# A change to a kernel

A Trainium2 kernel in Tile for eight cores. Each change is traced through the code before it is run; then its result is given, and at the end why.

## The inputs

From the reference program:

~~~python
D_MODEL = 1024
BATCH = 1
SEQ = 512
DEPTH = 1
SB_HEADS = 16
SB_HEAD_DIM = 64
SB_WIDTH = SB_HEADS * SB_HEAD_DIM
CONV_CHANNELS = D_MODEL
CONV_WIDTH = 31
D_FF = 2816
Q_BLOCK = 128
N_SUBLAYERS = 3
N_MOD = 3
MACARON_WEIGHT = 0.5
DEEPNORM_ALPHA = (2.0 * DEPTH) ** 0.25
DEEPNORM_BETA = (8.0 * DEPTH) ** -0.25
LN_EPS = 1e-5
IN_SPLITS = (SB_WIDTH, SB_WIDTH, SB_WIDTH, CONV_CHANNELS, CONV_CHANNELS, D_MODEL, D_MODEL)
IN_WIDTH = sum(IN_SPLITS)
kernel_name = "hybrid_stickbreak_conformer_macaron_deepnorm_adaln"
_first_inputs = setup_float32
~~~

The reference program's inputs, by name, type and shape, before any split over the cores:

~~~text
x: bfloat16 [1, 512, 1024]
c: bfloat16 [1, 1024]
w_ada: bfloat16 [1, 1024, 9216]
b_ada: bfloat16 [1, 9216]
ffn1_w_gu: bfloat16 [1, 1024, 5632]
ffn1_w_down: bfloat16 [1, 2816, 1024]
ln1_g: bfloat16 [1, 1024]
ln1_b: bfloat16 [1, 1024]
w_in: bfloat16 [1, 1024, 7168]
w_sb_out: bfloat16 [1, 1024, 1024]
conv_w: bfloat16 [1, 31, 1024]
conv_b: bfloat16 [1, 1024]
conv_ln_g: bfloat16 [1, 1024]
conv_ln_b: bfloat16 [1, 1024]
w_conv_out: bfloat16 [1, 1024, 1024]
w_out: bfloat16 [1, 1024, 1024]
ln2_g: bfloat16 [1, 1024]
ln2_b: bfloat16 [1, 1024]
ffn2_w_gu: bfloat16 [1, 1024, 5632]
ffn2_w_down: bfloat16 [1, 2816, 1024]
ln3_g: bfloat16 [1, 1024]
ln3_b: bfloat16 [1, 1024]
~~~

## The kernel

This version passes the check below.

~~~python
from concourse import mybir
import concourse.bass as bass
F32 = mybir.dt.float32
BF = mybir.dt.bfloat16
I32 = mybir.dt.int32
ACT = mybir.ActivationFunctionType
ALU = mybir.AluOpType
RG = [list(range(8))]
ALPHA = 2.0 ** 0.25
EPS = 1e-5
C = 256
NC = 2
COLS8 = ("core_a", "core_b", "hbm")
MMB = 4
ATB = 4
def input_shard_spec():
    return {
        "c": (None, COLS8),
        "w_ada": (None, COLS8, None),
        "ffn1_w_down": (None, COLS8, None),
        "ffn2_w_down": (None, COLS8, None),
        "conv_w": (None, None, COLS8),
        "conv_b": (None, COLS8),
    }
def kernel(tc, ins, outs):
    nc = tc.nc
    out = outs[0]
    with (
        tc.sbuf_pool(name="wts", bufs=1) as wp,
        tc.sbuf_pool(name="big", bufs=1) as bp,
        tc.sbuf_pool(name="tmp", bufs=2) as tp,
        tc.psum_pool(name="ps", bufs=4) as pp,
    ):
        G(nc, tc, ins, out, wp, bp, tp, pp).run()
def advance(g, n=1):
    for _ in range(n):
        next(g, None)
def drain(g):
    for _ in g:
        pass
def weave(main, *sides):
    for i, _ in enumerate(main):
        for at, g, n in sides:
            if at == i:
                advance(g, n)
def mix(*turns):
    left = [[g, n] for g, n in turns]
    while any(n for _, n in left):
        for t in left:
            if t[1]:
                advance(t[0])
                t[1] -= 1
class G:
    def __init__(self, nc, tc, ins, out, wp, bp, tp, pp):
        self.nc, self.tc, self.ins, self.out = nc, tc, ins, out
        self.wp, self.bp, self.tp, self.pp = wp, bp, tp, pp
        self.trig = {}
    def mm(self, shape, dt=F32):
        return self.pp.tile(shape, dt, name="mm", tag="mm", bufs=MMB)
    def att(self, shape, dt=F32):
        return self.pp.tile(shape, dt, name="att", tag="att", bufs=ATB)
    def bc(self, ap2, n):
        return ap2.unsqueeze(2).to_broadcast([ap2.shape[0], ap2.shape[1], n])
    def run(self):
        tc, bp = self.tc, self.bp
        recv = {}
        def rt(name, shape, dt=BF):
            recv[name] = bp.tile(shape, dt, name=name)
        rt("mA", [128, 8, 16], F32)
        rt("mB", [128, 8, 24], F32)
        rt("mC", [128, 8, 32], F32)
        for c in range(NC):
            rt(f"rs{c}", [128, 2, 8, 128])
            rt(f"u2{c}", [128, 8, 8, 32])
            rt(f"ca{c}", [128, 8, 32])
            rt(f"gt{c}", [128, 8, 64])
            rt(f"at{c}", [128, 8, 32])
        bufs = [t[:] for t in recv.values()]
        recv = {n: t[:].rearrange("p r b t -> p r (b t)") if n[0] == "u" else t[:] for n, t in recv.items()}
        for c in range(NC):
            rs, u = recv.pop(f"rs{c}"), recv[f"u2{c}"]
            recv[f"u3{c}"] = u
            for h in range(2):
                recv[f"rs1{c}{h}"] = recv[f"rs2{c}{h}"] = rs[:, h]
                recv[f"o{c}{h}"] = u[64 * h : 64 * h + 64]
        names = list(recv)
        with tc.collective(replica_groups=RG, shared_outs=bufs, sems=len(names)) as cc:
            self.cc = cc
            self.recv = recv
            self.sem = dict(zip(names, cc.sems))
            E = mybir.EngineType
            with tc.manual_schedule(engines={E.PE, E.Activation, E.DVE, E.Pool, E.SP}):
                self.body()
    def send(self, name, src, pattern, a2a):
        dst = self.recv[name]
        kw = {"rearrange": pattern} if a2a else {"repeat": pattern}
        inc = self.cc.remote_dma_broadcast_einops(dst, src, remote_sem=self.sem[name], **kw)
        self.trig[name] = self.cc.last_trigger
        self.cc.wait_inc(self.sem[name], inc, acquire=[dst])
    def preload(self, f):
        t = self.tp.tile([128, 1], F32, name="pl", tag="pl")
        self.nc.scalar.activation(t[:], self.onesm[:, 0:1], f)
    def warm(self, n):
        ps = self.mm([128, 128])
        for _ in range(n):
            self.nc.tensor.matmul(ps[:], lhsT=self.ident[:], rhs=self.ident[:], start=True, stop=True)
    def behind(self, load, name):
        t = self.trig[name]
        t = getattr(t, "ins", t)
        self.tc.add_manual_dep(
            load.ins, t.name, mybir.DependencyInfo(mybir.DependencyClass.Sync, mybir.DependencyReason.DATA), reason="gate"
        )
    def consts(self):
        nc, bp = self.nc, self.bp
        self.ident = bp.tile([128, 128], BF, name="ident")
        nc.gpsimd.memset(self.ident[:], 1.0)
        nc.gpsimd.affine_select(
            out=self.ident[:], in_=self.ident[:], pattern=[[-1, 128]], compare_op=ALU.is_equal,
            fill=0.0, base=0, channel_multiplier=1,
        )
        self.nones = bp.tile([128, 128], BF, name="nones")
        nc.gpsimd.memset(self.nones[:], -1.0)
        self.h4 = bp.tile([128, 4, 30 + 512], BF, name="h4")
        for i in (0, 256, 512):
            nc.gpsimd.memset(self.h4[:, :, i : i + 30], 0.0)
        self.id4 = bp.tile([128, 32], BF, name="id4")
        nc.gpsimd.tensor_tensor(out=self.id4[:], in0=self.ident[:, 0:32], in1=self.ident[:, 32:64], op=ALU.add)
        for t in (2, 3):
            nc.gpsimd.tensor_tensor(
                out=self.id4[:], in0=self.id4[:], in1=self.ident[:, 32 * t : 32 * t + 32], op=ALU.add
            )
        self.onesm = bp.tile([128, 128], BF, name="onesm")
        nc.gpsimd.memset(self.onesm[:], 1.0 / 1024.0)
        self.ntri = bp.tile([128, 128], BF, name="ntri")
        nc.gpsimd.affine_select(
            out=self.ntri[:], in_=self.nones[:], pattern=[[-1, 128]], compare_op=ALU.is_ge,
            fill=0.0, base=0, channel_multiplier=1,
        )
        self.negm = bp.tile([128, 128], BF, name="negm")
        nc.gpsimd.memset(self.negm[:], -1e30)
        nc.gpsimd.affine_select(
            out=self.negm[:], in_=self.negm[:], pattern=[[-1, 128]], compare_op=ALU.is_ge,
            fill=0.0, base=0, channel_multiplier=1,
        )
    def loads_first(self):
        nc, wp, bp, ins = self.nc, self.wp, self.bp, self.ins
        self.wada = wp.tile([128, 72, 128], BF, name="wada", tag="early1")
        self.wf = self.wada[:].rearrange("p a b -> p (a b)")
        nc.sync.dma_start(out=self.wf[:, 0:2048], in_=ins["w_ada"][0][:, 0:2048])
        self.cT = bp.tile([128, 1], BF, name="cT")
        nc.scalar.dma_start(out=self.cT[:], in_=ins["c"].rearrange("o p -> p o"))
        self.xu = wp.tile([128, 8192], BF, name="xu", tag="early2")
        self.x = self.xu[:, 0:4096].rearrange("p (b d) -> p b d", b=4)
        self.u1 = self.xu[:, 4096:8192].rearrange("p (b d) -> p b d", b=8)
        self.xr = ins["x"][0].rearrange("(b p) d -> p b d", p=128)
        nc.sync.dma_start(out=self.x[:, 0:2, :], in_=self.xr[:, 0:2, :])
        self.va = bp.tile([72, 128], BF, name="va")
        nc.scalar.dma_start(out=self.va[:], in_=ins["b_ada"][0].rearrange("(i f) -> i f", i=72))
        self.pid = nc.sync.partition_id()
        self.wgu, self.wd = {}, {}
        self.load_gu(1, 0, slice(0, 4))
        self.vcw = bp.tile([33, 128], BF, name="vcw")
        nc.gpsimd.memset(self.vcw[0:32, 96:128], 0.0)
        self.vln = bp.tile([64, 128], BF, name="vln")
    LNV = ["ln1_g", "ln1_b", "ln2_g", "ln2_b", "conv_ln_g", "conv_ln_b", "ln3_g", "ln3_b"]
    def load_vecs(self, eng, a, b):
        for n in range(a, b):
            eng.dma_start(
                out=self.vln[8 * n : 8 * n + 8, :], in_=self.ins[self.LNV[n]][0].rearrange("(k p) -> k p", p=128)
            )
    def load_gu(self, n, j, ks=slice(0, 8)):
        nc, pid = self.nc, self.pid
        if n not in self.wgu:
            self.wgu[n] = self.wp.tile([128, 8, 2, 352], BF, name=f"wgu{n}", tag="wgu")
        src = self.ins[f"ffn{n}_w_gu"][0].rearrange("(k p) (j f) -> p k j f", p=128, j=2)
        return nc.sync.dma_start(
            out=self.wgu[n][:, ks, j, :], in_=src[:, ks, j, bass.ds(pid * 352, 352)]
        )
    def load_d(self, n):
        nc = self.nc
        w = self.wd[n] = self.wp.tile([128, 3, 1024], BF, name=f"wd{n}", tag="wd")
        src = self.ins[f"ffn{n}_w_down"][0]
        r = nc.sync.dma_start(out=w[:, 0:2, :], in_=src[0:256, :].rearrange("(k p) d -> p k d", p=128))
        nc.sync.dma_start(out=w[0:96, 2, :], in_=src[256:352, :])
        return r
    def load_ada(self, a, b):
        return self.nc.sync.dma_start(out=self.wf[:, 128 * a : 128 * b], in_=self.ins["w_ada"][0][:, 128 * a : 128 * b])
    def load_win(self, cols):
        src = self.ins["w_in"][0].rearrange("(k p) (i f) -> p k i f", p=128, i=7)
        o = self.pid * 128
        return [
            self.nc.sync.dma_start(out=self.win[:, :, i, :], in_=src[:, :, i, bass.ds(o, 128)]) for i in cols
        ]
    def load_sq(self, name, tag, half):
        if half == 0:
            self.wo[name] = self.wp.tile([128, 8, 1024], BF, name=name, tag=tag)
        w = self.wo[name]
        src = self.ins[name][0].rearrange("(k p) f -> p k f", p=128)
        r = [
            self.nc.sync.dma_start(out=w[:, k : k + 2, :], in_=src[:, k : k + 2, :])
            for k in range(4 * half, 4 * half + 4, 2)
        ]
        return r[0]
    def mods_part(self, name, i0, n):
        nc, bp = self.nc, self.bp
        ps = self.mm([128, n])
        for i in range(n):
            nc.tensor.matmul(ps[:, i : i + 1], lhsT=self.wada[:, i0 + i, :], rhs=self.scT[:], start=True, stop=True)
        part = bp.tile([128, n], F32, name="part" + name)
        nc.vector.tensor_copy(part[:], ps[:])
        self.send(name, part[:], "R p i -> S p R i", False)
    def mods_sum(self, name, i0, n):
        nc, bp = self.nc, self.bp
        red = bp.tile([128, n], F32, name="red" + name)
        nc.vector.tensor_reduce(
            out=red[:], in_=self.recv[name].rearrange("p r i -> p i r"), op=ALU.add, axis=mybir.AxisListType.X
        )
        mod = bp.tile([128, n // 8, 8], F32, name="mod" + name)
        nc.vector.tensor_tensor(
            out=mod[:].rearrange("p i f -> p (i f)"), in0=red[:], in1=self.bada[:, i0 : i0 + n], op=ALU.add
        )
        return mod
    def t8(self, name):
        return self.bp.tile([128, 8], F32, name=name)
    def vec(self, n):
        return self.vln_t[:, 8 * n : 8 * n + 8]
    def fold(self, nm, n, sh, sc):
        nc, t8, vec = self.nc, self.t8, self.vec
        g, b, s = t8(f"G{nm}"), t8(f"B{nm}"), t8(f"s{nm}")
        nc.vector.tensor_scalar(out=s[:], in0=sc, scalar1=1.0, scalar2=None, op0=ALU.add)
        nc.vector.tensor_tensor(out=g[:], in0=vec(n), in1=s[:], op=ALU.mult)
        nc.vector.tensor_tensor(out=b[:], in0=vec(n + 1), in1=s[:], op=ALU.mult)
        nc.vector.tensor_tensor(out=b[:], in0=b[:], in1=sh, op=ALU.add)
        ag, ab = t8(f"ag{nm}"), t8(f"ab{nm}")
        nc.vector.tensor_scalar(out=ag[:], in0=vec(n), scalar1=ALPHA, scalar2=None, op0=ALU.mult)
        nc.vector.tensor_scalar(out=ab[:], in0=vec(n + 1), scalar1=ALPHA, scalar2=None, op0=ALU.mult)
        return g[:], b[:], ag[:], ab[:]
    def scaled(self, name, ap, f):
        t = self.t8(name)
        self.nc.vector.tensor_scalar(out=t[:], in0=ap, scalar1=f, scalar2=None, op0=ALU.mult)
        return t[:]
    def xstage(self, c, evac):
        nc = self.nc
        pss = []
        for f2 in range(4):
            ps = self.att([128, 2, C], BF)
            for i in range(2):
                fb = 2 * f2 + i
                for b in range(2):
                    nc.tensor.transpose(
                        ps[:, i, 128 * b : 128 * b + 128], self.x[:, 2 * c + b, 128 * fb : 128 * fb + 128], self.ident[:]
                    )
            pss.append(ps)
            if c == 0:
                yield
        for f2, ps in enumerate(pss):
            for i in range(2):
                fb = 2 * f2 + i
                o = self.u1[:, fb, C * c : C * c + C]
                if evac[fb] == "D":
                    nc.vector.tensor_scalar(
                        out=o, in0=ps[:, i], scalar1=self.sc1p[:, fb : fb + 1], scalar2=self.sh1[:, fb : fb + 1],
                        op0=ALU.mult, op1=ALU.add,
                    )
                else:
                    nc.scalar.activation(
                        o, ps[:, i], ACT.Identity, bias=self.sh1[:, fb : fb + 1], scale=self.sc1p[:, fb : fb + 1]
                    )
            if c == 1:
                yield
    def xown(self):
        nc, bp = self.nc, self.bp
        ps = self.mm([128, 8, 64], BF)
        for fb in range(8):
            nc.tensor.transpose(ps[:, fb, :], self.xo[:, 128 * fb : 128 * fb + 128], self.ident[0:64, 0:64])
        self.xoT = bp.tile([128, 8, 64], BF, name="xoT")
        nc.scalar.copy(self.xoT[:], ps[:])
    def ffn(self, n, c, rhs, gs, evac):
        nc = self.nc
        wgu, wd = self.wgu[n], self.wd[n]
        hT = self.tp.tile([128, 3, C], BF, name=f"hT{n}", tag="hT")
        sas = []
        for j in range(2):
            for m in range(3):
                M = 128 if m < 2 else 96
                p = self.mm([128, C])
                for k in range(8):
                    nc.tensor.matmul(
                        p[:M, :], lhsT=wgu[:, k, j, 128 * m : 128 * m + M], rhs=rhs(k), start=(k == 0), stop=(k == 7)
                    )
                if j == 0:
                    sa = self.tp.tile([128, C], F32, name="sa", tag="sa", bufs=4)
                    nc.scalar.activation(sa[:M, :], p[:M, :], ACT.Silu)
                    sas.append(sa)
                else:
                    nc.vector.tensor_tensor(out=hT[:M, m, :], in0=sas[m][:M, :], in1=p[:M, :], op=ALU.mult)
                yield
        snd = self.tp.tile([128, 2, 8, 4, 32], BF, name="snd", tag="snd")
        for fb in range(8):
            ps = self.mm([128, C])
            for k in range(3):
                K = 128 if k < 2 else 96
                nc.tensor.matmul(
                    ps[:], lhsT=wd[:K, k, 128 * fb : 128 * fb + 128], rhs=hT[:K, k, :], start=(k == 0), stop=(k == 2)
                )
            pv = ps[:].rearrange("p (s t) -> p s t", t=32)
            g = gs()
            if evac[fb] == "A":
                nc.scalar.activation(snd[:, fb // 4, :, fb % 4, :], pv, ACT.Copy, scale=g[:, fb : fb + 1])
            else:
                nc.vector.tensor_scalar(
                    out=snd[:, fb // 4, :, fb % 4, :], in0=pv, scalar1=g[:, fb : fb + 1], scalar2=None, op0=ALU.mult
                )
            if fb % 4 == 3:
                h = fb // 4
                self.send(f"rs{n}{c}{h}", snd[:, h].rearrange("p s b t -> p s (b t)"), "R p S f -> S p R f", True)
            yield
    def pre_norm(self, n, c, add):
        nc, tp = self.nc, self.tp
        ps = self.mm([128, 8, 32])
        pre = tp.tile([128, 8, 32], F32, name="pre", tag="pre")
        pb = tp.tile([128, 2, 8, 32], BF, name="pb", tag="pb")
        for h in range(2):
            fb = slice(4 * h, 4 * h + 4)
            r = self.recv[f"rs{n}{c}{h}"]
            for k in range(8):
                nc.tensor.matmul(
                    ps[:, fb, :].rearrange("p b t -> p (b t)"), lhsT=self.ident[:], rhs=r[:, k, :],
                    start=(k == 0), stop=(k == 7),
                )
            add(fb, ps[:, fb], pre[:, fb])
            nc.scalar.activation(pb[:, 1, fb], pre[:, fb], ACT.Square)
            nc.vector.tensor_copy(pb[:, 0, fb], pre[:, fb])
            yield
        return pre, pb
    def norm(self, pre, pb, g, b, odt, root=False, halves=False):
        nc, tp = self.nc, self.tp
        st = self.mm([128, 2, 32])
        if pre.dtype == BF:
            for i, src in ((0, pre), (1, pb[:, 1])):
                for fb in range(8):
                    nc.tensor.matmul(st[:, i, :], lhsT=self.onesm[:], rhs=src[:, fb, :], start=(fb == 0), stop=(fb == 7))
        else:
            for fb in range(8):
                nc.tensor.matmul(st[:], lhsT=self.onesm[:], rhs=pb[:, :, fb, :], start=(fb == 0), stop=(fb == 7))
        V = nc.vector
        def sm(name):
            return tp.tile([128, 32], F32, name=name, tag=name)
        s = tp.tile([128, 2, 32], F32, name="st", tag="st")
        V.tensor_copy(s[:], st[:])
        yield
        m2, v, y, t = sm("m2"), sm("v"), sm("y"), sm("t")
        V.tensor_tensor(out=m2[:], in0=s[:, 0, :], in1=s[:, 0, :], op=ALU.mult)
        yield
        d = tp.tile([128, 8, 32], F32, name="d", tag="d")
        V.scalar_tensor_tensor(out=v[:], in0=s[:, 1, :], scalar=EPS, in1=m2[:], op0=ALU.add, op1=ALU.subtract)
        yield
        if not root:
            V.tensor_tensor(out=d[:], in0=pre[:], in1=s[:, 0, :].unsqueeze(1).to_broadcast([128, 8, 32]), op=ALU.subtract)
            yield
        V.tensor_scalar(out=v[:], in0=v[:], scalar1=EPS, scalar2=None, op0=ALU.max)
        yield
        dg = tp.tile([128, 8, 32], F32, name="dg", tag="dg")
        if root:
            nc.gpsimd.tensor_tensor(
                out=d[:], in0=pre[:], in1=s[:, 0, :].unsqueeze(1).to_broadcast([128, 8, 32]), op=ALU.subtract
            )
            nc.gpsimd.tensor_tensor(out=dg[:], in0=d[:], in1=self.bc(g, 32), op=ALU.mult)
            nc.scalar.activation(t[:], v[:], ACT.Sqrt)
            V.reciprocal(out=y[:], in_=t[:])
            yield
        else:
            V.tensor_scalar(
                out=y[:].bitcast(I32), in0=v[:].bitcast(I32), scalar1=-0.5, scalar2=float(0x5F3759DF),
                op0=ALU.mult, op1=ALU.add,
            )
            yield
            V.tensor_tensor(out=dg[:], in0=d[:], in1=self.bc(g, 32), op=ALU.mult)
            yield
            for _ in range(2):
                V.tensor_tensor(out=t[:], in0=y[:], in1=y[:], op=ALU.mult)
                yield
                V.scalar_tensor_tensor(out=t[:], in0=t[:], scalar=-0.5, in1=v[:], op0=ALU.mult, op1=ALU.mult)
                yield
                V.scalar_tensor_tensor(out=y[:], in0=t[:], scalar=1.5, in1=y[:], op0=ALU.add, op1=ALU.mult)
                yield
        rb = y[:].unsqueeze(1).to_broadcast([128, 8, 32])
        o = tp.tile([128, 8, 32], odt, name="no", tag="no" + str(odt))
        for fb in (slice(0, 4), slice(4, 8)) if halves else (slice(0, 8),):
            n = fb.stop - fb.start
            V.tensor_tensor(out=dg[:, fb], in0=dg[:, fb], in1=y[:].unsqueeze(1).to_broadcast([128, n, 32]), op=ALU.mult)
            if not halves:
                yield
            V.tensor_tensor(out=o[:, fb], in0=dg[:, fb], in1=self.bc(b[:, fb], 32), op=ALU.add)
        return o, d, rb
    def ln_resid(self, c, pre, pb, tabs, uname, store):
        nc, tp = self.nc, self.tp
        g, b, ag, ab = tabs
        u, d, rb = yield from self.norm(pre, pb, g, b, BF)
        self.send(f"{uname}{c}", u[:].rearrange("p b t -> p (b t)"), "R p f -> S p R f", False)
        yield
        ax = tp.tile([128, 8, 32], F32, name="ax" + uname, tag="ax" + uname)
        nc.gpsimd.tensor_tensor(out=ax[:], in0=d[:], in1=rb, op=ALU.mult)
        nc.gpsimd.tensor_tensor(out=ax[:], in0=ax[:], in1=self.bc(ag, 32), op=ALU.mult)
        nc.gpsimd.tensor_tensor(out=ax[:], in0=ax[:], in1=self.bc(ab, 32), op=ALU.add)
        store[c] = ax
    def ln1(self, c):
        def add(fb, ps, out):
            self.nc.vector.scalar_tensor_tensor(
                out=out, in0=self.xoT[:, fb, 32 * c : 32 * c + 32], scalar=ALPHA, in1=ps, op0=ALU.mult, op1=ALU.add
            )
        pre, pb = yield from self.pre_norm(1, c, add)
        yield from self.ln_resid(c, pre, pb, self.t2, "u2", self.ax1)
        yield
    def win_step(self, c, which):
        nc = self.nc
        u = self.recv[f"u2{c}"].rearrange("p r (b t) -> p r b t", t=32)
        cols = slice(C * c, C * c + C)
        for w in which:
            if w == "t":
                pvt = self.mm([128, 2, 128], BF)
                for tb in range(2):
                    nc.tensor.transpose(pvt[:, tb, :], vT[:, 128 * tb : 128 * tb + 128], self.ident[:])
                nc.vector.tensor_copy(self.vt[:, 2 * c : 2 * c + 2, :], pvt[:])
                continue
            ps = self.mm([128, C])
            i = "qkvabGH".index(w)
            for k in range(8):
                nc.tensor.matmul(ps[:], lhsT=self.win[:, k, i, :], rhs=u[:, :, k, :], start=(k == 0), stop=(k == 7))
            if w == "b":
                th = self.tp.tile([128, C], F32, name="th", tag="th")
                nc.scalar.activation(th[:], ps[:], ACT.Tanh, scale=0.5)
            elif w == "a":
                hb = self.tp.tile([128, C], BF, name="hb", tag="hb")
                nc.vector.scalar_tensor_tensor(
                    out=hb[:], in0=th[:], scalar=1.0, in1=ps[:], op0=ALU.add, op1=ALU.mult
                )
                for t in range(4):
                    i = 30 + C * c - t
                    for g in range(4):
                        nc.scalar.dma_start(
                            out=self.h4[32 * t : 32 * t + 32, g, i : i + C], in_=hb[32 * g : 32 * g + 32, :]
                        )
            elif w == "q":
                nc.vector.tensor_scalar(
                    out=self.qT[:, cols], in0=ps[:], scalar1=0.125, scalar2=None, op0=ALU.mult
                )
            elif w == "k":
                nc.vector.tensor_copy(self.kT[:, cols], ps[:])
            elif w == "v":
                vT = self.tp.tile([128, C], BF, name="vT", tag="vT")
                nc.vector.tensor_copy(vT[:], ps[:])
            else:
                j = "GH".index(w)
                if j == 0:
                    gs = self.tp.tile([128, 8, 2, 32], BF, name="gs", tag="gs")
                nc.scalar.activation(gs[:, :, j, :], ps[:].rearrange("p (s t) -> p s t", t=32), ACT.Tanh, scale=0.5)
                if j == 1:
                    self.send(f"gt{c}", gs[:].rearrange("p s j t -> p (s j t)"), "R p (S f) -> S p R f", True)
            yield
    def conv(self, c):
        nc = self.nc
        ps = self.mm([128, C])
        for r in range(8):
            for g in range(4):
                nc.tensor.matmul(
                    ps[32 * g : 32 * g + 32, :], lhsT=self.w4[:, 4 * r + g, :],
                    rhs=self.h4[:, g, C * c + 4 * r : C * c + 4 * r + C],
                    start=(r == 0), stop=(r == 7), tile_position=(0, 32 * g), skip_group_check=True,
                )
        cs = self.tp.tile([128, C], BF, name="cs", tag="cs")
        nc.vector.tensor_scalar(out=cs[:], in0=ps[:], scalar1=self.convb, scalar2=None, op0=ALU.add)
        self.send(f"ca{c}", cs[:], "R p (S t) -> S p R t", True)
        yield
    def conv_ln(self, c):
        nc, tp = self.nc, self.tp
        pre = self.recv[f"ca{c}"]
        pb = tp.tile([128, 2, 8, 32], BF, name="pb", tag="pb")
        nc.scalar.activation(pb[:, 1], pre, ACT.Square)
        yield
        h, _, _ = yield from self.norm(pre, pb, self.hcg, self.hcb, F32)
        yield
        th = tp.tile([128, 8, 32], F32, name="cth", tag="cth")
        nc.scalar.activation(th[:], h[:], ACT.Tanh)
        yield
        s = tp.tile([128, 8, 32], BF, name="cslu", tag="cslu")
        nc.vector.scalar_tensor_tensor(out=s[:], in0=th[:], scalar=1.0, in1=h[:], op0=ALU.add, op1=ALU.mult)
        self.cs[c] = s
        yield
    def attention(self, c):
        nc, tp = self.nc, self.tp
        nj = 2 * (c + 1)
        t0 = C * c
        lo = [max(0, 128 * j - t0) for j in range(nj)]
        pairs = [list(range(b, b + 2)) for b in range(0, nj, 2)]
        zs, sbs, ws = {}, {}, {}
        def act(out, ps, pr, f):
            if 128 * pr[1] < t0:
                nc.scalar.activation(out[:], ps[:], f)
                return
            for n, j in enumerate(pr):
                nc.scalar.activation(out[:, n, lo[j] :], ps[:, n, lo[j] :], f)
        for h in range(2):
            hp = slice(64 * h, 64 * h + 64)
            for pr in pairs:
                ps = self.att([128, 2, C])
                for n, j in enumerate(pr):
                    nc.tensor.matmul(
                        ps[:, n, lo[j] :], lhsT=self.kT[hp, 128 * j : 128 * j + 128], rhs=self.qT[hp, t0 + lo[j] : t0 + C],
                        start=(n == 0), stop=True, skip_group_check=True,
                    )
                    if 128 * j >= t0:
                        nc.tensor.matmul(
                            ps[:, n, lo[j] : lo[j] + 128], lhsT=self.ident[:], rhs=self.negm[:],
                            start=False, stop=True, skip_group_check=True,
                        )
                sb = tp.tile([128, 2, C], BF, name="sb", tag="sb", bufs=4)
                act(sb, ps, pr, ACT.Softplus)
                for n, j in enumerate(pr):
                    zs[h, j], sbs[h, j] = (ps, n), (sb, n)
            yield
        for h in range(2):
            for pr in pairs:
                for j in pr:
                    ps, n = zs[h, j]
                    for jj in range(j, nj):
                        sb, nn = sbs[h, jj]
                        nc.tensor.matmul(
                            ps[:, n, lo[jj] :], lhsT=(self.ntri if jj == j else self.nones)[:], rhs=sb[:, nn, lo[jj] :],
                            start=False, stop=True, skip_group_check=True,
                        )
                w = tp.tile([128, 2, C], BF, name="w", tag="w", bufs=4)
                act(w, ps, pr, ACT.Exp)
                for n, j in enumerate(pr):
                    ws[h, j] = (w, n)
            yield
        po = self.mm([128, C])
        for h in range(2):
            hp = slice(64 * h, 64 * h + 64)
            for j in range(nj):
                w, n = ws[h, j]
                nc.tensor.matmul(
                    po[hp, lo[j] :], lhsT=self.vt[:, j, 64 * h : 64 * h + 64], rhs=w[:, n, lo[j] :],
                    start=(j == 0), stop=(j == nj - 1), skip_group_check=True,
                )
        ao = tp.tile([128, C], BF, name="ao", tag="ao")
        nc.scalar.copy(ao[:], po[:])
        self.send(f"at{c}", ao[:], "R p (S t) -> S p R t", True)
        yield
    def proj(self, name, rhs):
        ps = self.mm([128, 8, 32])
        w = self.wo[name]
        for fb in range(8):
            for k in range(8):
                self.nc.tensor.matmul(
                    ps[:, fb, :], lhsT=w[:, k, 128 * fb : 128 * fb + 128], rhs=rhs[:, k, :], start=(k == 0), stop=(k == 7)
                )
        return ps
    def merge(self, c, order):
        nc, tp = self.nc, self.tp
        g = self.recv[f"gt{c}"]
        a = tp.tile([128, 8, 32], F32, name="ma", tag="ma")
        b = tp.tile([128, 8, 32], F32, name="mb", tag="mb")
        m = tp.tile([128, 8, 32], BF, name="mo", tag="mo")
        for w in order:
            if w == "c":
                pc = self.proj("w_conv_out", self.cs[c])
                nc.vector.scalar_tensor_tensor(
                    out=b[:], in0=g[:, :, 32:64], scalar=1.0, in1=pc[:], op0=ALU.add, op1=ALU.mult
                )
            else:
                py = self.proj("w_sb_out", self.recv[f"at{c}"])
                nc.vector.scalar_tensor_tensor(
                    out=a[:], in0=g[:, :, 0:32], scalar=1.0, in1=py[:], op0=ALU.add, op1=ALU.mult
                )
            if w == order[1]:
                nc.vector.tensor_tensor(out=m[:], in0=a[:], in1=b[:], op=ALU.add)
            yield
        po = self.proj("w_out", m)
        pre = tp.tile([128, 8, 32], F32, name="pre", tag="pre")
        nc.vector.tensor_tensor(out=a[:], in0=po[:], in1=self.bc(self.hg2, 32), op=ALU.mult)
        nc.vector.tensor_tensor(out=pre[:], in0=a[:], in1=self.ax1[c][:], op=ALU.add)
        pb = tp.tile([128, 2, 8, 32], BF, name="pb", tag="pb")
        nc.scalar.activation(pb[:, 1], pre[:], ACT.Square)
        nc.vector.tensor_copy(pb[:, 0], pre[:])
        yield
        yield from self.ln_resid(c, pre, pb, self.t3, "u3", self.ax2)
        yield
    def final(self, c):
        nc, tp = self.nc, self.tp
        def add(fb, ps, out):
            nc.vector.tensor_tensor(out=out, in0=ps, in1=self.ax2[c][:, fb], op=ALU.add)
        if c == 1:
            self.preload(ACT.Sqrt)
        pre, pb = yield from self.pre_norm(2, c, add)
        o, _, _ = yield from self.norm(pre, pb, self.vec(6), self.vec(7), BF, root=c == 1, halves=c == 1)
        yield
        pt = self.mm([128, 2, 128], BF)
        os_ = tp.tile([128, C], BF, name="os", tag="os")
        dst = self.out[0, C * c : C * c + C, :].rearrange("(r t) (q f) -> q t r f", t=32, q=4)
        for e in range(2):
            ep = slice(64 * e, 64 * e + 64)
            for fb in range(4 * e, 4 * e + 4):
                q, h = fb // 2, fb % 2
                nc.tensor.transpose(pt[32 * q : 32 * q + 32, h, :], o[:, fb, :], self.ident[:], tile_position=(0, 32 * q))
            nc.vector.tensor_copy(os_[ep], pt[ep].rearrange("p h f -> p (h f)"))
            if e == 0 and c == 0:
                continue
            for k in range(e + 1 if c == 0 else 1):
                k = k if c == 0 else e
                self.send(f"o{c}{k}", os_[64 * k : 64 * k + 64], "R p f -> S p R f", False)
        yield
        for q in range(4):
            oa = self.recv[f"o{c}{q // 2}"]
            (nc.sync if q % 2 == 0 or c == 0 else nc.scalar).dma_start(
                out=dst[q], in_=oa[32 * (q % 2) : 32 * (q % 2) + 32]
            )
        yield
    def body(self):
        nc, bp, wp = self.nc, self.bp, self.wp
        self.consts()
        self.loads_first()
        self.qT = bp.tile([128, 512], BF, name="qT")
        self.kT = bp.tile([128, 512], BF, name="kT")
        self.vt = bp.tile([128, 4, 128], BF, name="vt")
        self.win = wp.tile([128, 8, 7, 128], BF, name="win")
        self.ax1, self.ax2, self.cs, self.wo, self.acc = {}, {}, {}, {}, {}
        self.scT = bp.tile([128, 1], BF, name="scT")
        nc.scalar.activation(self.scT[:], self.cT[:], ACT.Silu)
        self.warm(18)
        self.mods_part("mA", 0, 16)
        self.warm(6)
        self.behind(self.load_gu(1, 0, slice(4, 8)), "mA")
        self.load_ada(16, 40)
        self.load_gu(1, 1)
        self.load_d(1)
        nc.sync.dma_start(out=self.x[:, 2:4, :], in_=self.xr[:, 2:4, :])
        self.xo = bp.tile([64, 1024], BF, name="xo")
        for c in range(2):
            nc.sync.dma_start(
                out=self.xo[32 * c : 32 * c + 32, :], in_=self.ins["x"][0, bass.ds(self.pid * 32 + C * c, 32), :]
            )
        for r in range(8):
            n = 4 if r < 7 else 3
            nc.scalar.dma_start(
                out=self.vcw[4 * r : 4 * r + 4, 0 : 32 * n].rearrange("g (t c) -> g t c", c=32),
                in_=self.ins["conv_w"][0, 4 * r : 4 * r + n, :].rearrange("t (g c) -> g t c", c=32),
            )
        nc.scalar.dma_start(out=self.vcw[32:33, :], in_=self.ins["conv_b"][:, :])
        self.load_vecs(nc.scalar, 0, 3)
        pv = self.mm([128, 72], BF)
        nc.tensor.transpose(pv[:], self.va[:], self.ident[0:72, 0:72])
        xa = self.xstage(0, "DADADADD")
        advance(xa, 4)
        self.warm(6)
        self.bada = bp.tile([128, 72], F32, name="bada")
        nc.vector.tensor_copy(self.bada[:], pv[:])
        mod = self.mods_sum("mA", 0, 16)
        self.sh1 = mod[:, 0, :]
        self.sc1p = self.t8("sc1p")
        nc.vector.tensor_scalar(out=self.sc1p[:], in0=mod[:, 1, :], scalar1=1.0, scalar2=None, op0=ALU.add)
        drain(xa)
        self.load_vecs(nc.scalar, 3, 8)
        self.w4 = bp.tile([128, 32, 32], BF, name="w4")
        cw = bp.tile([128, 33], F32, name="cw")
        cwh = bp.tile([128, 32], BF, name="cwh")
        self.convb = cw[:, 32:33]
        def conv_weights():
            pv = self.mm([128, 33], BF)
            nc.tensor.transpose(pv[:], self.vcw[:], self.ident[0:33, 0:33])
            nc.vector.tensor_copy(cw[:], pv[:])
            nc.vector.tensor_scalar(out=cwh[:], in0=pv[:, 0:32], scalar1=0.5, scalar2=None, op0=ALU.mult)
            nc.gpsimd.tensor_tensor(
                out=self.w4[:], in0=self.id4[:].unsqueeze(1).to_broadcast([128, 32, 32]), in1=self.bc(cwh[:], 32),
                op=ALU.mult,
            )
            yield
        def mid_mods():
            self.mods_part("mB", 16, 24)
            self.behind(self.load_win((4, 3, 0))[0], "mB")
            yield
            pv = self.mm([128, 64], BF)
            nc.tensor.transpose(pv[:], self.vln[:], self.ident[0:64, 0:64])
            self.vln_t = bp.tile([128, 64], F32, name="vln_t")
            nc.vector.tensor_copy(self.vln_t[:], pv[:])
            mod = self.mods_sum("mB", 16, 24)
            self.hg1 = self.scaled("hg1", mod[:, 0, :], 0.5)
            yield
            self.t2 = self.fold("2", 0, mod[:, 1, :], mod[:, 2, :])
            self.hcg = self.scaled("hcg", self.vec(4), 0.5)
            self.hcb = self.scaled("hcb", self.vec(5), 0.5)
            yield
        mods = mid_mods()
        xb = self.xstage(1, "DADADADA")
        weave(
            self.ffn(1, 0, lambda k: self.u1[:, k, 0:C], lambda: self.hg1, "ADADADAD"),
            (1, conv_weights(), 1), (1, mods, 1), (5, mods, 1), *[(i, xb, 1) for i in (6, 7, 8, 9)],
        )
        ld = self.load_win((1, 2, 5, 6))
        self.behind(ld[0], "rs101")
        self.xown()
        advance(mods)
        l1a, l1b = self.ln1(0), self.ln1(1)
        weave(
            self.ffn(1, 1, lambda k: self.u1[:, k, C : 2 * C], lambda: self.hg1, "AAAAAAAA"),
            *[(i, l1a, n) for i, n in ((0, 1), (1, 1), (2, 5), (3, 4), (4, 4), (5, 3))],
        )
        drain(l1a)
        self.behind(self.load_ada(40, 72), "rs111")
        self.load_sq("w_conv_out", "early2", 0)
        def last_mods():
            self.mods_part("mC", 40, 32)
            yield
            mod = self.mods_sum("mC", 40, 32)
            self.hg2 = self.scaled("hg2", mod[:, 0, :], 0.5)
            self.hg3 = self.scaled("hg3", mod[:, 3, :], 0.5)
            self.t3 = self.fold("3", 2, mod[:, 1, :], mod[:, 2, :])
            yield
        mods = last_mods()
        at0, at1 = self.attention(0), self.attention(1)
        c0, c1 = self.conv_ln(0), self.conv_ln(1)
        weave(
            self.win_step(0, "baqkvGtH"),
            *[(i, l1b, n) for i, n in ((0, 1), (1, 1), (2, 4), (3, 6), (4, 6))], (5, mods, 1), (6, at0, 2),
        )
        drain(l1b)
        self.behind(self.load_sq("w_conv_out", "early2", 1), "u21")
        drain(self.conv(0))
        advance(mods, 1)
        self.behind(self.load_sq("w_sb_out", "early1", 0), "ca0")
        self.load_sq("w_sb_out", "early1", 1)
        mg0, mg1 = self.merge(0, "sc"), self.merge(1, "cs")
        advance(at0, 2)
        wb = self.win_step(1, "baqkvtGH")
        advance(wb, 1)
        advance(c0, 1)
        advance(wb, 1)
        advance(c0, 5)
        advance(at0)
        advance(wb, 1)
        advance(c0, 11)
        advance(wb, 1)
        advance(at1, 2)
        drain(self.conv(1))
        self.behind(self.load_sq("w_out", "wout", 0), "ca1")
        self.load_sq("w_out", "wout", 1)
        self.load_gu(2, 0)
        self.load_gu(2, 1)
        self.load_d(2)
        drain(c0)
        advance(mg0)
        advance(wb, 1)
        advance(mg0)
        advance(c1)
        advance(at1)
        advance(c1, 16)
        advance(wb, 1)
        advance(mg0)
        advance(at1)
        advance(c1)
        advance(mg0, 1)
        advance(wb, 1)
        advance(mg0, 2)
        advance(wb, 1)
        advance(mg0, 2)
        advance(at1)
        advance(mg0, 10)
        advance(mg1, 2)
        self.preload(ACT.Silu)
        advance(mg0, 7)
        drain(c1)
        drain(mg0)
        f0, f1 = self.final(0), self.final(1)
        u = self.recv["u30"].rearrange("p r (b t) -> p r b t", t=32)
        weave(
            self.ffn(2, 0, lambda k: u[:, :, k, :], lambda: self.hg3, "AAAAADAD"),
            *[(i, mg1, n) for i, n in ((0, 1), (2, 6), (3, 3), (4, 4), (5, 4))],
        )
        drain(mg1)
        u_ = self.recv["u31"].rearrange("p r (b t) -> p r b t", t=32)
        weave(
            self.ffn(2, 1, lambda k: u_[:, :, k, :], lambda: self.hg3, "AAAAADAD"),
            *[(i, f0, n) for i, n in ((1, 1), (2, 1), (3, 4), (4, 4), (5, 7), (13, 1))],
        )
        advance(f1, 1)
        drain(f0)
        self.warm(8)
        advance(f1, 2)
        self.warm(34)
        drain(f1)
~~~

## The check

Each version is built for the chip and then run in the instruction-level simulator with its race detector on. The run must end, and the outputs must be finite and agree with the reference within bounds. A version can fail by a data race, a semaphore race, a deadlock, NaN or inf, wrong values, a read of memory that it has not written, or a refusal by the build. The simulator fills memory that was never written with NaN and refuses most reads of bytes that still belong to an earlier tile. Tile gives a tile its slot at its first write; tiles of one tag take their slots in the order in which the code first writes them, while other ready work may be reordered; a deadlock over slots is found when the kernel is built.

## Change 1, to the kernel above

~~~diff
--- before.py
+++ after.py
@@ -120,9 +120,10 @@
         )
         self.nones = bp.tile([128, 128], BF, name="nones")
         nc.gpsimd.memset(self.nones[:], -1.0)
-        self.h4 = bp.tile([128, 4, 30 + 512], BF, name="h4")
-        for i in (0, 256, 512):
-            nc.gpsimd.memset(self.h4[:, :, i : i + 30], 0.0)
+        self.h = bp.tile([128, 3 + 512], BF, name="h")
+        nc.gpsimd.memset(self.h[:, 0:3], 0.0)
+        self.h4 = bp.tile([128, 4, 28 + 512], BF, name="h4")
+        nc.gpsimd.memset(self.h4[:, :, 0:28], 0.0)
         self.id4 = bp.tile([128, 32], BF, name="id4")
         nc.gpsimd.tensor_tensor(out=self.id4[:], in0=self.ident[:, 0:32], in1=self.ident[:, 32:64], op=ALU.add)
         for t in (2, 3):
@@ -160,7 +161,7 @@
         self.wgu, self.wd = {}, {}
         self.load_gu(1, 0, slice(0, 4))
         self.vcw = bp.tile([33, 128], BF, name="vcw")
-        nc.gpsimd.memset(self.vcw[0:32, 96:128], 0.0)
+        nc.gpsimd.memset(self.vcw[0:32, 0:32], 0.0)
         self.vln = bp.tile([64, 128], BF, name="vln")
     LNV = ["ln1_g", "ln1_b", "ln2_g", "ln2_b", "conv_ln_g", "conv_ln_b", "ln3_g", "ln3_b"]
     def load_vecs(self, eng, a, b):
@@ -417,6 +418,22 @@
         u = self.recv[f"u2{c}"].rearrange("p r (b t) -> p r b t", t=32)
         cols = slice(C * c, C * c + C)
         for w in which:
+            if w == "s":
+                for g2 in range(2):
+                    ps = self.mm([128, 2, C])
+                    for n in range(2):
+                        for t in range(4):
+                            gp, tp = slice(64 * g2 + 32 * n, 64 * g2 + 32 * n + 32), slice(32 * t, 32 * t + 32)
+                            nc.tensor.matmul(
+                                ps[tp, n, :], lhsT=self.ident[gp, gp], rhs=self.h[gp, C * c + t : C * c + t + C],
+                                start=(n == 0), stop=True, tile_position=(gp.start, tp.start), skip_group_check=True,
+                            )
+                    o = self.h4[:, 2 * g2 : 2 * g2 + 2, 28 + C * c : 28 + C * c + C]
+                    if g2 == 0:
+                        nc.scalar.copy(o, ps[:])
+                    else:
+                        nc.vector.tensor_copy(o, ps[:])
+                continue
             if w == "t":
                 pvt = self.mm([128, 2, 128], BF)
                 for tb in range(2):
@@ -431,16 +448,9 @@
                 th = self.tp.tile([128, C], F32, name="th", tag="th")
                 nc.scalar.activation(th[:], ps[:], ACT.Tanh, scale=0.5)
             elif w == "a":
-                hb = self.tp.tile([128, C], BF, name="hb", tag="hb")
                 nc.vector.scalar_tensor_tensor(
-                    out=hb[:], in0=th[:], scalar=1.0, in1=ps[:], op0=ALU.add, op1=ALU.mult
-                )
-                for t in range(4):
-                    i = 30 + C * c - t
-                    for g in range(4):
-                        nc.scalar.dma_start(
-                            out=self.h4[32 * t : 32 * t + 32, g, i : i + C], in_=hb[32 * g : 32 * g + 32, :]
-                        )
+                    out=self.h[:, 3 + C * c : 3 + C * c + C], in0=th[:], scalar=1.0, in1=ps[:], op0=ALU.add, op1=ALU.mult
+                )
             elif w == "q":
                 nc.vector.tensor_scalar(
                     out=self.qT[:, cols], in0=ps[:], scalar1=0.125, scalar2=None, op0=ALU.mult
@@ -464,7 +474,7 @@
         for r in range(8):
             for g in range(4):
                 nc.tensor.matmul(
-                    ps[32 * g : 32 * g + 32, :], lhsT=self.w4[:, 4 * r + g, :],
+                    ps[32 * g : 32 * g + 32, :], lhsT=self.w4[:, 8 * g + r, :],
                     rhs=self.h4[:, g, C * c + 4 * r : C * c + 4 * r + C],
                     start=(r == 0), stop=(r == 7), tile_position=(0, 32 * g), skip_group_check=True,
                 )
@@ -640,14 +650,18 @@
             nc.sync.dma_start(
                 out=self.xo[32 * c : 32 * c + 32, :], in_=self.ins["x"][0, bass.ds(self.pid * 32 + C * c, 32), :]
             )
-        for r in range(8):
-            n = 4 if r < 7 else 3
-            nc.scalar.dma_start(
-                out=self.vcw[4 * r : 4 * r + 4, 0 : 32 * n].rearrange("g (t c) -> g t c", c=32),
-                in_=self.ins["conv_w"][0, 4 * r : 4 * r + n, :].rearrange("t (g c) -> g t c", c=32),
+        cwd = self.ins["conv_w"][0]
+        for g in range(4):
+            nc.sync.dma_start(
+                out=self.vcw[8 * g + 1 : 8 * g + 8, :].rearrange("r (t c) -> r t c", c=32),
+                in_=cwd[3:31, 32 * g : 32 * g + 32].rearrange("(r t) c -> r t c", t=4),
             )
-        nc.scalar.dma_start(out=self.vcw[32:33, :], in_=self.ins["conv_b"][:, :])
-        self.load_vecs(nc.scalar, 0, 3)
+        nc.sync.dma_start(
+            out=self.vcw[0:32:8, 32:128].rearrange("g (t c) -> g t c", c=32),
+            in_=cwd[0:3, :].rearrange("t (g c) -> g t c", c=32),
+        )
+        nc.sync.dma_start(out=self.vcw[32:33, :], in_=self.ins["conv_b"][:, :])
+        self.load_vecs(nc.sync, 0, 8)
         pv = self.mm([128, 72], BF)
         nc.tensor.transpose(pv[:], self.va[:], self.ident[0:72, 0:72])
         xa = self.xstage(0, "DADADADD")
@@ -660,7 +674,6 @@
         self.sc1p = self.t8("sc1p")
         nc.vector.tensor_scalar(out=self.sc1p[:], in0=mod[:, 1, :], scalar1=1.0, scalar2=None, op0=ALU.add)
         drain(xa)
-        self.load_vecs(nc.scalar, 3, 8)
         self.w4 = bp.tile([128, 32, 32], BF, name="w4")
         cw = bp.tile([128, 33], F32, name="cw")
         cwh = bp.tile([128, 32], BF, name="cwh")
@@ -720,7 +733,7 @@
         at0, at1 = self.attention(0), self.attention(1)
         c0, c1 = self.conv_ln(0), self.conv_ln(1)
         weave(
-            self.win_step(0, "baqkvGtH"),
+            self.win_step(0, "baqskvGtH"),
             *[(i, l1b, n) for i, n in ((0, 1), (1, 1), (2, 4), (3, 6), (4, 6))], (5, mods, 1), (6, at0, 2),
         )
         drain(l1b)
@@ -731,7 +744,7 @@
         self.load_sq("w_sb_out", "early1", 1)
         mg0, mg1 = self.merge(0, "sc"), self.merge(1, "cs")
         advance(at0, 2)
-        wb = self.win_step(1, "baqkvtGH")
+        wb = self.win_step(1, "baqskvtGH")
         advance(wb, 1)
         advance(c0, 1)
         advance(wb, 1)
~~~

### Trace

**Step 1. The hunks, in order.**
- `consts`: `h4` goes from width 542 to 540, with only 0:28 zeroed. A new `h`, `[128, 515]` BF, has 0:3 zeroed.
- `loads_first`: the zeroed corner of `vcw` moves from columns 96:128 to 0:32.
- `win_step`: a new branch `"s"` runs 16 matmuls per call into two `mm` tiles `[128, 2, 256]` F32, then two copies into `h4`.
- `win_step "a"`: the `hb` tile and its 16 scalar-queue DMAs go. The result lands in `h`.
- `conv`: `w4` is indexed by `8 * g + r` instead of `4 * r + g`.
- `body`: `conv_w` loads become four DMAs plus one with partition step 8. `conv_b` and all `load_vecs` move to sync.
- Order strings: `"baqskvGtH"` and `"baqskvtGH"`.

**Step 2. Do the new tap offsets agree with the weights?** `h[:, 3 + time]` holds the signal. Branch `"s"` puts `h[gp, C*c + t + tau]` into `h4[32t.., g, 28 + C*c + tau]`, so column x of block t holds time x - 31 + t. `conv` reads x = C*c + 4r + tau, which is time C*c + tau + (4r + t) - 31. Causal tap k multiplies time tau + k - 30, so k = 4r + t - 1.
First: r=0, t=0 is k=-1, which needs a zero weight. Middle: r=3, t=2 is k=13. Last: r=7, t=3 is k=30.
In `vcw`, row 8g+r' with r' from 1 takes `cwd[3:31]` at 3 + 4(r'-1) + t = 4r' + t - 1. Row 8g takes taps 0..2 in columns 32:128, and columns 0:32 stay zero from the memset. After the transpose, column 8g+r is what `w4[:, 8 * g + r, :]` selects. Weights and data agree.

**Step 3. Is every byte of `h` and `h4` written before it is read?** At c=0, `"s"` reads `h` columns 0 to 258; 0:3 come from the memset and 3:259 from `"a"`. At c=1 it reads 256 to 514; 256:259 come from the first chunk and 259:515 from the second. The tile ends at 515.
`conv(0)` reads `h4` 0:284, made of the memset 0:28 and the copy 28:284. `conv(1)` reads up to 256 + 28 + 256 = 540, exactly the width. The c=1 copy writes 284:540, outside what `conv(0)` reads. No hole and no overrun.

**Step 4. Is `"s"` issued before each `conv`?** `"s"` ends in `continue`, so it shares a yield with `k`. The first string yields after b, a, q, s+k, v, G, t+H: seven turns as before, so the weave indexes hold. `wb` has had four turns (b, a, q, s+k) when `conv(1)` is called. The writers come first in program order.

**Step 5. Names.** `gp, tp = slice(...), slice(...)` makes `tp` local to `win_step`. That function uses `self.tp.tile(...)` everywhere, so the pool is not hidden. `th` from `"b"` is still live at `"a"`, and the rebound `ps` is not used after `continue`.

**Step 6. Loads and space.** `vcw[0:32:8, 32:128]` steps partitions in dim 0 only, with t and c inside the row; the source `[3, 128]` gives g, t, c. The earlier memset overlaps these writes and tracked dependencies order it. Sources 28 x 32 split as 7 x 4 x 32. `vln` is read only in `mid_mods`, after all eight loads.
Space per partition before padding: `h` adds 1030 bytes, `h4` loses 16 and two `hb` slots lose 1024, so this sum falls slightly.

**Step 7. Operands of the new matmuls.** `self.ident[gp, gp]` is a 32 x 32 identity starting at partition 64*g2 + 32*n. `rhs` is bf16 on the same partitions. The output is `ps[tp, n, :]`, 256 fp32 columns. `tile_position=(gp.start, tp.start)` equals the start partitions. bf16 starts at odd elements are 2-byte aligned. The copies read PSUM on ScalarE and VectorE, which is allowed.

**Step 8. Does `start=(n == 0)` lose data?** One `ps` is 2 x 256 x 4 = 2048 bytes, one whole bank. For n=0, each of four matmuls clears the bits of its own quadrant and writes columns 0:256. For n=1 in that quadrant, the bits of columns 256:512 are clear, so it overwrites. If the matmuls run one after another, the values are right.

**Step 9. Do they run one after another?** For g2=0 the issue order is tile positions (0,0), (0,32), (0,64), (0,96), then (32,0), (32,32), (32,64), (32,96). All eight write the same bank. The first four differ only in column tile and touch different quadrants, which is allowed.
The fifth, (32,0), uses another row tile and writes quadrant 0, columns 256:512, of the bank that (0,0) writes. The sixth pairs with (0,32) in quadrant 1, and the last with (0,96) in quadrant 3. For g2=1 the row tiles are 64 and 96, with the same pattern.
The Trainium skill's page on PSUM says different row tiles may not access one PSUM bank at the same time, that software must keep them apart, and that two such writes into one bank and quadrant raise a collision at four or more fp32 columns. Here there are 256.

**Step 10. Does anything separate the two row tiles?** No instruction stands between the loops over `n`. Both row tiles read `self.ident` and `self.h`, already complete for the first matmul, so the second group meets no new wait. Two TensorE instructions on one tile get queue order only, with no semaphore. The skill's TensorE page says matmuls on different row groups run concurrently, with starts about 4 ns apart, while 256 columns last over 100 ns. In-order completion does not prevent overlap, and disjoint columns do not help because the clash is per bank and quadrant. The suspicion stands.

**Step 11. Do older lines have this shape?** `attention` slices `kT[hp, ...]` at row 0 or 64, but each `h` takes its own `self.att` tile, and the `negm` matmul spans all rows. `conv` and `final` vary only the column tile. Row tiles sharing a bank are new here.

**Step 12. Slot order of `mm`.** Each `"s"` tile is filled and then copied out with no dependence on a later `mm` tile, so four slots in written order leave no cycle.

**Step 13. Weighing.** Indexes, weights, bounds, slots and space all close. What remains is the pair (0, 32t) and (32, 32t) writing one bank × quadrant with nothing between them, on every `"s"` call and every core. The forecast is a PSUM bank conflict between two row tiles, reported as a race. The uncertainty is whether the check models this clash; if it does not, the arithmetic would come out right.

Verdict before the run: it fails with a data race (chance of passing: 35 in 100).

### Result

The version failed with a data race.

~~~text
concourse.bass_interp.WorkerRaceCondition: Worker process crashed during simulation: 1 (exit code 1), 2 (exit code 1), 3 (exit code 1), 4 (exit code 1), 5 (exit code 1), 6 (exit code 1), 7 (exit code 1)
Worker 1 raised bass_rust.PsumBankConflict: PSUM bank conflict (core 0): PE WRITE(mm_749) and the earlier PE WRITE(mm_749) both use PSUM bank 3, partitions 0-31, and nothing orders them: the earlier instruction is PE instruction #660 and engine PE is only synchronized with PE instructions through #626. PSUM collision: two Tensor Engine matmuls from different row tiles (stationary operands at SBUF partitions 0 and 32, tiling mode 32x32) write the same PSUM bank quadrant (partitions 0-31 and 0-31) without ordering. The PE array runs different row tiles of one tiling mode concurrently; on trn2 th [cut]
Prior Instruction I-750 :  PE Matmult out=[dt.float32@mm_749_set:[[512, 32], [1, 256]]] in=[dt.bfloat16@h_129_set:[[515, 32], [1, 256]], dt.bfloat16@ident_124_set:[[128, 32], [1, 32]]] start_tensor_calc=True stop_tensor_calc=True tile_size=(32, 32) tile_position=(0, 0) ldweights=False  layer=timed_kernel
Current Instruction I-754 :  PE Matmult out=[dt.float32@mm_749_set+256:[[512, 32], [1, 256]]] in=[dt.bfloat16@h_129_set+16480:[[515, 32], [1, 256]], dt.bfloat16@ident_124_set+4128:[[128, 32], [1, 32]]] start_tensor_calc=False stop_tensor_calc=True tile_size=(32, 32) tile_position=(32, 0) ldweights=False  layer=timed_kernel
Prior Instruction Traceback:
File "kernel.py", line 34, in kernel
G(nc, tc, ins, out, wp, bp, tp, pp).run()
File "kernel.py", line 93, in run
self.body()
File "kernel.py", line 735, in body
weave(
File "kernel.py", line 42, in weave
for i, _ in enumerate(main):
~~~

## Trying a fix

Steps 9 and 10 found it: I-750 (the earlier, PE #660) at (0, 0) and I-754 at (32, 0) both write mm_749, bank 3, partitions 0-31; PE is synchronized only through #626. The repair must keep one row tile per bank; full-height selectors do so without another PSUM tile.

~~~diff
--- before.py
+++ after.py
@@ -426,6 +426,6 @@
                             gp, tp = slice(64 * g2 + 32 * n, 64 * g2 + 32 * n + 32), slice(32 * t, 32 * t + 32)
                             nc.tensor.matmul(
-                                ps[tp, n, :], lhsT=self.ident[gp, gp], rhs=self.h[gp, C * c + t : C * c + t + C],
-                                start=(n == 0), stop=True, tile_position=(gp.start, tp.start), skip_group_check=True,
+                                ps[tp, n, :], lhsT=self.ident[:, gp], rhs=self.h[:, C * c + t : C * c + t + C],
+                                start=(n == 0), stop=True, tile_position=(0, tp.start), skip_group_check=True,
                             )
                     o = self.h4[:, 2 * g2 : 2 * g2 + 2, 28 + C * c : 28 + C * c + C]
~~~

All sixteen matmuls now span every row and differ only in column tile, the shape conv already uses. The columns gp of ident pick the same 32 rows of h; other rows add zero times finite, written data. Bits, both banks and both copies per call stay as before, so no slot count or space changes. The remaining risk is a second fault behind the first, in the h4 copies or the later order; steps 2 to 6 argue against it. Chance of passing: 88 in 100.

The patched version passed the check.

The pass confirms that the bank clash was the fault and that the taps, loads and bounds of the change hold in the check; the patched version was not run on a chip. The patch cures it: one row tile is left, with the values, both PSUM tiles and both copies kept. It gives up overlap between row tiles. "The repair must keep one row tile per bank" is too strong: a wait between the two row groups would also do.

## Why change 1 failed

The rule is in the message and on the PSUM page of the Trainium skill: different row tiles must not write one bank and quadrant at the same time. Before the change, `hb` reached `h4` by DMAs, so these lines had no matmul at all.

The clash is not only the simulator's: the page reports error 1004 on trn2 for such writes at four or more fp32 columns, and here there are 256. This kernel was not run on a chip.

The trace in hindsight. The forecast was right. Steps 9 and 10 decided it, and the message names the first and fifth matmuls that they pair. The recounts hold: 2048 bytes per tile, eight matmuls per tile, reads of `h` up to column 514, of `h4` up to column 539 of a width of 540, seven turns in the weave over `win_step(0, ...)` and four turns of `wb` before `conv(1)`. Step 11's claim also holds: each `self.att` tile in `attention` receives 64-row operands from one `h` only. In step 6 the memset of `vcw[0:32, 0:32]` overlaps only the four loads of rows `8 * g + 1` to `8 * g + 7`; the load with partition step 8 writes columns 32:128, which the memset does not touch. The result settles step 13's doubt whether the check models the clash. No second fault showed; the patched version keeps the new tap layout and loads that steps 2 to 6 closed.

To carry over. When a change adds matmuls whose operands start at different SBUF partitions with distinct row tiles, check that no two row tiles of one tiling mode write the same PSUM bank and quadrant without a wait or an explicit drain between them, since queue order and disjoint columns do not separate them.
